# A change to a kernel

A Trainium2 kernel in raw Bass. Each change is traced through the code before it is run; then its result is given, and at the end why.

## The inputs

From the reference program:

~~~python
D_MODEL = 1024
BATCH = 1
SEQ = 256
DEPTH = 1
N_MEM = 256
D_MIX = D_MODEL
DN_HEADS = 4
DN_HEAD_DIM = 128
DN_WIDTH = DN_HEADS * DN_HEAD_DIM
CONV_WIDTH = 4
CHUNK = 64
S5_WIDTH = D_MIX - DN_WIDTH
S5_CH_PER_GROUP = 16
S5_GROUPS = S5_WIDTH // S5_CH_PER_GROUP
S5_STATE = 64
X_HEADS = 4
X_HEAD_DIM = D_MODEL // X_HEADS
D_FF = -(-8 * D_MODEL // (3 * 256)) * 256
EPS = 1e-6
OFF_Q = 0
OFF_K = OFF_Q + DN_WIDTH
OFF_V = OFF_K + DN_WIDTH
OFF_Z = OFF_V + DN_WIDTH
OFF_A = OFF_Z + DN_WIDTH
OFF_B = OFF_A + DN_HEADS
OFF_U = OFF_B + DN_HEADS
D_IN = OFF_U + S5_WIDTH
DEPTH_2 = 2
HEAD_DIM = 64
N_HEADS = D_MODEL // HEAD_DIM
N_SB_HEADS = N_HEADS // 2
N_MOBA_HEADS = N_HEADS - N_SB_HEADS
N_FOX_HEADS = N_HEADS
Q_BLOCK = 128
MOBA_BLOCK = 256
MOBA_TOPK = 3
ROPE_THETA = 10000.0
MEM_LEN = 256
XA_HEADS = 4
XA_HEAD_DIM = 64
XA_DIM = XA_HEADS * XA_HEAD_DIM
D_FF_2 = 2816
CONV_WIDTH_2 = 3
RMS_EPS = 1e-6
NEG_INF = -1e9
N_EVEN = (DEPTH_2 + 1) // 2
N_ODD = DEPTH_2 // 2
def setup_inputs(seed=0):
    out = dict(first_inputs(seed))
    for name, value in second_inputs(seed + 1).items():
        if name != "x":
            out[name + "_2"] = value
    return out
def setup_inputs(seed=0):
    import zlib
    import numpy as np
    out = dict(_drawn_inputs(seed))
    spreads = {}
    factors = {'norm_mix_g': 3.097,
     'dn_norm_g': 4.849,
     's5_a_re': 8.0,
     's5_a_im': 3.014,
     's5_b_re': 4.348,
     's5_b_im': 4.272,
     's5_c_re': 4.276,
     's5_c_im': 4.274,
     's5_log_dt': 3.15,
     's5_b_glu': 8.0,
     'norm_x_g': 8.0,
     'norm_mem_g': 8.0,
     'norm_ffn_g': 3.123,
     'norm_mix_g_2': 3.486,
     'norm_xa_g_2': 8.0,
     'norm_mem_g_2': 8.0,
     'norm_ffn_g_2': 2.951,
     'ffn_conv_b_2': 2.914,
     'final_norm_g_2': 2.791}
    for name, (base, spread) in spreads.items():
        noise = np.random.default_rng([zlib.crc32(name.encode()), seed]).standard_normal(out[name].shape)
        drawn = base * np.exp(spread * noise) if base else spread * noise
        out[name] = __import__('jax').numpy.asarray(drawn.astype(out[name].dtype))
    for name, factor in factors.items():
        out[name] = (out[name] * factor).astype(out[name].dtype)
    return out
~~~

## The kernel

This version passes the check below. Parts that the changes do not touch are left out, as marked.

~~~python
from contextlib import ExitStack
import numpy as np
import concourse.bass as bass
from concourse import mybir
P = 128
T = 256
D = 1024
KD = D // P
TT = T // P
F32, F32R, BF16, I32 = mybir.dt.float32, mybir.dt.float32r, mybir.dt.bfloat16, mybir.dt.int32
ACT = mybir.ActivationFunctionType
ALU = mybir.AluOpType
AX = mybir.AxisListType
EPS = 1e-6
NF = 22
# ... lines 16 to 21 left out
LINEARS = [
# ... lines 23 to 29 left out
FIRST, _n = {}, 0
for _name, _kind, _k, _m in LINEARS:
    FIRST[_name] = _n
# ... lines 33 to 35 left out
KIND = {name: kind for name, kind, _, _ in LINEARS}
# ... lines 37 to 53 left out
PAR, _n = {}, 0
for _name, _w in [("g_mix", 8), ("g_x", 8), ("g_mem", 8), ("g_ffn", 8), ("g_fin", 8), ("g2_mix0", 8), ("g2_mix1", 8),
# ... lines 56 to 62 stand in the diff
CON, _n = {}, 0
for _name, _w in [("ident", P), ("ones_d", P), ("ones_h", P), ("mask_le", P), ("levels", 7 * P),
# ... lines 65 to 68 left out
CON_COLS = _n
# ... lines 70 to 99 left out
class Signals:
# ... lines 101 to 103 left out
    def sem(self, label):
        if label not in self.sems:
            self.sems[label] = self.ctx.enter_context(self.nc.semaphore(label))
            self.counts[label] = 0
        return self.sems[label]
    def inc(self, label, *events, by=1):
        sem = self.sem(label)
        self.counts[label] += by
        for e in events:
            assert e not in self.events, e
            self.events[e] = (label, self.counts[label])
        return sem, by
    def at(self, event):
        if self.known is None:
            return self.sem("first_pass"), 1
        label, value = self.known[event]
        return self.sem(label), value
# ... lines 121 to 127 stand in the diff
        inc, at, last = sig.inc, sig.at, sig.last
        def sb(name, shape, dt=F32):
            return ctx.enter_context(nc.sbuf_tensor(name, shape, dt))
# ... lines 131 to 133 left out
        H = sb("h", [P, KD, T])
        AH, AL = sb("a_hi", [P, KD, T], F32R), sb("a_lo", [P, KD, T], F32R)
# ... lines 136 to 138 left out
        PARS, CONS = sb("pars", [P, PAR_COLS]), sb("cons", [P, CON_COLS])
        BFC = sb("bf_consts", [P, 2, P], BF16)
        FOX_SEL = sb("fox_selector", [P, 16], BF16)
        R, MR1, MR2 = (sb(n, [P, T])[:] for n in ("rstd", "mem_rstd1", "mem_rstd2"))
        RC = sb("rstd_cols", [P, 3, TT])
        SQ = sb("squares", [P, 2, T])
        HG = sb("gained", [P, 2, T])
        SMALL = sb("small", [P, 512])
        ARENA_COLS = 18944
        ARENA = sb("arena", [P, ARENA_COLS])
        PS = ctx.enter_context(nc.psum_tensor("banks", [P, 8, 512], F32))
        bank = [PS[:, i, :] for i in range(8)]
# ... lines 151 to 159 left out
        def par(name, i=0, rows=slice(0, P), n=1):
            return PARS[rows, PAR[name] + i:PAR[name] + i + n]
        def con(name, w=None, at_=0, rows=slice(0, P)):
            c = CON[name] + at_
            return CONS[rows, c:c + w]
        ident = con("ident", P)
        eps_c, one_c, half_pi_c = con("eps", 1), con("one", 1), con("half_pi", 1)
        def sel(h, lo, n, w=P):
# ... lines 168 to 170 left out
        A = (AH, AL)
        B = (BH, BL)
        QKV = area(0, 12, T)
        Z = area(3072, 4, T)
        U = area(4096, 4, T)
        XS = area(5120, 2, T)
# ... lines 177 to 192 left out
        SG = area(8704, 4, T)
        RN = area(16896, 2, T)
# ... lines 195 to 200 stand in the diff
        SBA, SBM = area(8192, 3, 384), area(9344, 2, 384)
        FS = area(9728, 6, T)
# ... lines 203 to 210 left out
        io_w = io["weights"]
        block = ctx.enter_context(nc.Block())
        @block.sync
# ... lines 214 to 227 stand in the diff
                    sp.wait_ge(*at(("h", "f0", 0)))
                    sp.dma_start(LATE, io["late"]).then_inc(*inc("late_landed", "late", by=16))
                    sp.dma_start(POSI, io["pos"].to_broadcast([P, T])).then_inc(*inc("pos_landed", "pos", by=16))
                if s >= RAW_SLOTS:
# ... lines 232 to 240 stand in the diff
            acc = [0]
            def acc_take(n=1):
# ... lines 243 to 251 left out
            def three(out, w, x, start, stop, weights_move=False, check=False):
                for n, (wi, xi) in enumerate(((0, 0), (0, 1), (1, 0))):
                    l, r = (x[xi], w[wi]) if weights_move else (w[wi], x[xi])
                    ins = mm(out, l, r, start=start and n == 0, stop=stop and n == 2, skip_group_check=check)
                return ins
            def blocks(s, b, n=1):
                c = slice(b * P, (b + n) * P)
# ... lines 259 to 265 stand in the diff
                for k in range(K):
                    b = m * K + k
                    s = FIRST[name] + b // 8
# ... lines 269 to 274 stand in the diff
                    if ev:
                        ins.then_inc(*inc("product_done", *ev))
            def tok_slot(name, j, x, x_ready):
# ... lines 278 to 281 left out
                for b in range(8 * j // w, 8 * (j + 1) // w):
# ... lines 283 to 285 left out
                    if nh == 0:
                        pe.wait_ge(*at(x_ready(k)))
                    for tt in range(TT):
# ... lines 289 to 293 left out
                        if ev:
                            ins.then_inc(*inc("product_done", *ev))
            tok_t = [0]
            def tok(name, x, x_ready):
                for j in range(SHAPE[name][0] * SHAPE[name][1] // 8):
                    tok_slot(name, j, x, x_ready)
# ... lines 300 to 315 stand in the diff
                    for g in range(4):
                        ins = tp(bank[3 + c][:, g * P:(g + 1) * P],
# ... lines 318 to 349 left out
            def delta_l2(i):
                if i == 0:
                    pe.wait_ge(*at(("rc", "mem1")))
# ... lines 353 to 426 left out
            for s, (name, j) in enumerate(STEPS):
                x, ready = {"w_in": (A, "x"), "m_k1": (B, "mem2b"), "m_v1": (B, "mem2b"), "m_k0": (A, "mem2a"),
# ... lines 429 to 437 left out
                    delta_gates()
                if s == BETA_AT:
# ... lines 440 to 446 stand in the diff
                    rstd_cols("mem2", MR2, bank[6])
                    rstd_cols("mem1", MR1, bank[7])
# ... lines 449 to 458 left out
            glu = lambda m: fm("glu", m, A, lambda k: ("glu_lo", "glu", k))
# ... lines 460 to 496 left out
            for i in range(4):
                pe.wait_ge(*at(("o_sq", i)))
                b = take(("on", i))
                mm(b[:, 0:T], con("ones_h", P), SQ[:, i % 2, :], start=True, stop=True).then_inc(
                    *inc("delta_pe", ("on", i)))
# ... lines 502 to 510 stand in the diff
                    if i < heads:
                        h = i
# ... lines 513 to 547 left out
            def values(tag, h, dims, v, causal, ready, probs):
                pe.wait_ge(*at(ready))
# ... lines 550 to 556 left out
                for dt in range(max(1, dims // P)):
                    for kt in range(TT):
# ... lines 559 to 562 left out
                        ins = mm(out, v[:, kt, c:c + min(dims, P)], probs(h, kt)[:, lo_t:T],
                                 start=kt == 0, stop=kt == TT - 1)
                ins.then_inc(*inc("values_done", ("o", tag, h)))
            for m in range(KD):
# ... lines 567 to 573 stand in the diff
                        for g in range(2):
                            t = acc_take()
                            out = bank[t % 2][:, 0:T]
                            slot_ready(s)
                            for k in range(KD):
                                if f == 0 and g == 0:
                                    pe.wait_ge(*at(("a_lo", tag, k)))
                                ins = three(out, blocks(s, k), pair(A, k), k == 0, k == KD - 1)
                            ins.then_inc(*inc("product_done", ("slot", s), (name, f, g)))
                            s += 1
                    if f:
                        slot_ready(s)
                        pe.wait_ge(*at(("act_lo", tag, f - 1)))
# ... lines 587 to 600 stand in the diff
                if not (name == "ab_q" and m == 4):
                    pe.wait_ge(*at(("roped", prev_rope(name, m))))
                mm(bank[3][:, 0:T], rot_m, (QF if name == "ab_q" else KF)[:, m, :], start=True,
# ... lines 604 to 613 stand in the diff
                    h = i
                    s = scores_bank(h)
# ... lines 616 to 622 left out
                    mm(s[:, T:T + P], KF[rows, tile, P:T], QF[rows, tile, P:T], start=False, stop=True,
                       skip_group_check=True).then_inc(*inc("scores_done", ("s", "sb", h)))
# ... lines 625 to 627 left out
                if 1 <= i <= 8:
# ... lines 629 to 634 left out
                    mm(s[:, T:T + P], con("n_tri", P), M[:, T:T + P], start=False, stop=True,
                       skip_group_check=True).then_inc(*inc("turned_done", ("sb_cum", h)))
            attention("moba", 8, 64, QF[:, 4:8, :], KF[:, 4:8, :], VF[:, :, 512:1024], True)
            residual("ab_o", B, lambda k: ("att_in", "sb" if k < 4 else "moba", k % 4), "xa0")
            for m in range(2):
# ... lines 640 to 651 stand in the diff
            for m in range(2):
# ... lines 653 to 659 stand in the diff
            done = [0]
            def ahead(s):
                while done[0] <= min(s + SPLIT_SLOTS - 1, SLOTS - 1):
                    n = done[0]
                    act.wait_ge(*at(("w_raw", n)))
                    if n >= SPLIT_SLOTS:
                        act.wait_ge(*at(("slot", n - SPLIT_SLOTS)))
                    do(WHI[:, n % SPLIT_SLOTS, :], RAW[:, n % RAW_SLOTS, :], ACT.Copy).then_inc(
                        *inc("w_hi_made", ("w_hi", n)))
                    done[0] += 1
            def ln_exp():
# ... lines 671 to 681 stand in the diff
                    act.wait_ge(*at(after))
                do(x[0][:, m, :], src, ACT.Copy).then_inc(*inc("input_hi", (key, tag, m)))
            def rstd(tag, dst, src=None, scale=1.0, rows=slice(0, P)):
                act.wait_ge(*at(("sum", tag, KD - 1)))
                do(dst, bank[2][:, 0:T] if src is None else src, ACT.Ln, bias=eps_c).then_inc(*inc("rstd", ("r_ln", tag)))
                act.wait_ge(*at(("r_ln", tag)))
                do(dst, dst, ACT.Exp, scale=-0.5).then_inc(*inc("rstd", ("r", tag)))
# ... lines 689 to 704 stand in the diff
            do(SMALL[:, 112:128], SMALL[:, 80:96], ACT.Sin, scale=SIN_2PI)
            do(SMALL[:, 144:160], SMALL[:, 80:96], ACT.Sin, scale=SIN_2PI / 2)
            act.wait_ge(*at("s5_abs"))
            do(SMALL[:, 128:144], SMALL[:, 96:112], ACT.Sin, scale=-SIN_2PI, bias=half_pi_c).then_inc(
                *inc("s5_act", "s5_trig"))
            act.wait_ge(*at("c_im"))
            do(CIM, CIM, ACT.Copy, scale=-1.0).then_inc(*inc("s5_act", "s5_cneg"))
            def s5_tables(n):
# ... lines 713 to 716 left out
                do(ei_, TR, ACT.Sin, scale=SIN_2PI).then_inc(*inc("s5_act", ("s5_ei", n)))
                do(er_, TR, ACT.Abs).then_inc(*inc("s5_act", ("s5_eabs", n)))
                act.wait_ge(*at(("s5_eabs", n)))
                do(er_, er_, ACT.Sin, scale=-SIN_2PI, bias=half_pi_c).then_inc(*inc("s5_act", ("s5_e", n)))
            def conv_first(c):
                act.wait_ge(*at(("xs", c)))
                do(QKV[:, c, :], XS[:, c % 2, :], ACT.Copy, scale=par("conv_w", 36 + c)).then_inc(
# ... lines 724 to 727 left out
            def tok_out(name, nh, dst, i):
                w = min(SHAPE[name][1], 4) * P
                for tt in range(TT):
                    act.wait_ge(*at((name, nh, tt)))
                    t = ACC_OF[name] + 2 * nh + tt
                    do(dst[:, tt, nh * w:(nh + 1) * w], bank[t % 2][:, 0:w], ACT.Copy, scale=RC[:, i, tt:tt + 1]).then_inc(
# ... lines 734 to 743 left out
            def delta_l2_squares(i):
# ... lines 745 to 748 left out
                do(XS, QKV[:, 2 * i:2 * i + 2, :], ACT.Square).then_inc(*inc("delta_act", ("qk_sq", i)))
            def delta_l2_norm(i):
# ... lines 751 to 753 left out
                do(RN, turn[("l2", i)][0].rearrange("p (a b) -> p a b", a=2), ACT.Ln, bias=eps_c, scale=-1.0).then_inc(
                    *inc("delta_act", ("free", ("l2", i))))
                act.wait_ge(*last("delta_act"))
                do(RN, RN, ACT.Exp, scale=-0.5).then_inc(*inc("delta_act", ("rn", i)))
# ... lines 758 to 782 left out
            def delta_rhs():
                for half in range(2):
# ... lines 785 to 787 left out
                    for i in range(4):
                        h, c = 2 * half + i // 2, i % 2
                        ins = do(RHS[:, 2 * h + c, :], b[:, i * P:(i + 1) * P], ACT.Copy,
                                 scale=SMALL[:, 420 + 8 * c + 4 + h:420 + 8 * c + 5 + h])
                    ins.then_inc(*inc("delta_act", ("rhs", half), ("free", ("vt", half))))
                act.wait_ge(*at("kt"))
                for h in range(4):
                    ins = do(KDEC[:, h, :], turn["kt"][0][:, h * P:(h + 1) * P], ACT.Copy,
                             scale=SMALL[:, 436 + h:437 + h])
# ... lines 797 to 852 left out
            def glu_out(m):
# ... lines 854 to 856 left out
                do(SG[:, m, :], bank[t % 2][:, 0:T], ACT.Sigmoid,
                   bias=par("b_glu", m)).then_inc(*inc("delta_act", ("sg", m), ("acc", t)))
# ... lines 859 to 902 left out
            def attention(tag, heads, dims, causal, out0=0):
                ln_exp()
                for i in range(heads + 4):
                    if i >= 4:
                        values_hi(tag, i - 4, dims, out0)
                    if i < heads:
# ... lines 909 to 912 left out
                        for tt in range(TT):
                            keys = (tt + 1) * P if causal else T
                            o = 448 + 8 * (h % 2)
                            do(PROB[:, h % 2, tt, 0:keys], scores_bank(h)[:, tt * T:tt * T + keys], ACT.Exp,
                               bias=SMALL[:, o + tt:o + tt + 1], accum_out=SMALL[:, o + 2 + tt:o + 3 + tt]).then_inc(
# ... lines 918 to 930 left out
            def values_hi(tag, h, dims, out0):
# ... lines 932 to 936 left out
                src = bank[6 + grp % 2][:, 0:n * T].rearrange("p (a b) -> p a b", a=n)
                do(BH[:, out0 + grp * n:out0 + (grp + 1) * n, :], src, ACT.Copy).then_inc(
# ... lines 939 to 943 left out
            def ffn(name, tag, tag_next, conv=None):
                silu_set()
                s = FIRST[name]
                for f in range(NF + 1):
                    if f < NF:
                        for g in range(2):
                            ahead(s)
                            s += 1
                            if conv is not None:
                                act.wait_ge(*at(("fs", tag, f, g)))
                                if f >= 2:
                                    act.wait_ge(*at(("fa", tag, f - 2)))
                                do(FC[:, 2 * (f % 2) + g, :], FS[:, 2 * (f % 3) + g, :], ACT.Identity,
                                   scale=par(f"cw{conv}", 88 + g * NF + f), bias=par(f"cb{conv}", g * NF + f)).then_inc(
                                    *inc("ffn_conv_first", ("fc", tag, f, g)))
                        buf = FS[:, 2 * (f % 3), :] if conv is None else FC[:, 2 * (f % 2), :]
                        act.wait_ge(*at(("fs", tag, f, 0) if conv is None else ("fcv", tag, f, 0)))
                        do(buf, buf, ACT.Silu).then_inc(*inc("ffn_silu", ("silu", tag, f)))
                    if f:
                        ahead(s)
                        s += 1
                    if f < NF:
                        act.wait_ge(*at(("fa", tag, f)))
                        if f >= 3:
# ... lines 968 to 983 stand in the diff
            act.wait_ge(*last("rope_act"))
            do(COS, COS, ACT.Sin, scale=-1.0, bias=half_pi_c).then_inc(*inc("rope_act", "cos"))
            plain("ab_q")
# ... lines 987 to 989 left out
            for i in range(8 + 4):
                if 2 <= i < 10:
                    h = i - 2
                    act.wait_ge(*at(("sb_arg", h)))
                    do(SBA[:, h % 3, :], SBA[:, h % 3, :], ACT.Exp).then_inc(*inc("sb_act", ("sb_a", h)))
                if i < 8:
# ... lines 996 to 1002 left out
                    do(a, a, ACT.Exp, scale=-1.0).then_inc(*inc("sb_act"))
                    act.wait_ge(*last("sb_act"))
                    do(a, a, ACT.Ln, bias=one_c).then_inc(*inc("sb_act", ("sb_ln", h)))
# ... lines 1006 to 1019 left out
            do(CK[0:96, :], CK[0:96, :], ACT.Exp, scale=-1.0).then_inc(*inc("rope_act"))
            act.wait_ge(*last("rope_act"))
            do(CK[0:96, :], CK[0:96, :], ACT.Ln, bias=one_c[0:96, :]).then_inc(*inc("rope_act", "fox_ln"))
# ... lines 1023 to 1030 left out
        def _(dve):
            v = nc.vector
            done = [0]
            def ahead(s):
                while done[0] <= min(s + SPLIT_SLOTS - 1, SLOTS - 1):
                    n = done[0]
                    if not lo_on_pool(n):
                        dve.wait_ge(*at(("w_hi", n)))
                        v.tensor_tensor(WLO[:, n % SPLIT_SLOTS, :], RAW[:, n % RAW_SLOTS, :],
                                        WHI[:, n % SPLIT_SLOTS, :].bitcast(F32), ALU.subtract).then_inc(
                            *inc("w_lo_made", ("w_lo", n)))
                    done[0] += 1
            def step(ins, *events, label="vector_step"):
                ins.then_inc(*inc(label, *events))
                dve.wait_ge(*last(label))
            def gain(tag, m, src, g, ready=None):
                if ready:
                    dve.wait_ge(*at(ready))
                if ("hg_used", tag, m) in hg_before:
                    dve.wait_ge(*at(hg_before["hg_used", tag, m]))
                v.tensor_scalar(HG[:, m % 2, :], src, par(g, m), None, ALU.mult).then_inc(
                    *inc("gained", ("hg", tag, m)))
            def lo(tag, m, x, src, key=("a_hi", "a_lo")):
                dve.wait_ge(*at((key[0], tag, m)))
                v.tensor_tensor(x[1][:, m, :], src, x[0][:, m, :].bitcast(F32), ALU.subtract).then_inc(
                    *inc("input_lo", (key[1], tag, m)))
            def prepare(tag, x, src, g, ready):
                for m in range(KD + 1):
                    if m < KD:
                        gain(tag, m, src[:, m, :], g, ready)
                    if m:
                        lo(tag, m - 1, x, HG[:, (m - 1) % 2, :])
# ... lines 1063 to 1068 stand in the diff
            turns, _, sin_, cos_, sinh_ = (SMALL[:, 80 + 16 * i:96 + 16 * i] for i in range(5))
            a_re, a_im = par("a_re", n=16), par("a_im", n=16)
            dve.wait_ge(*at("s5_dt"))
            step(v.tensor_tensor(th, a_im, dt, ALU.mult))
            step(v.tensor_scalar(f, th, 1.0 / TWO_PI, ROUND, ALU.mult, ALU.add))
# ... lines 1074 to 1107 left out
            def s5_input_matrix():
# ... lines 1109 to 1117 left out
                v.tensor_tensor(w[1], w[1], w[3], ALU.add).then_inc(*inc("vector_step", "s5_bb"))
# ... lines 1119 to 1164 left out
            def w_in_out(m):
                dve.wait_ge(*at(("w_in", m)))
                t = ACC_OF["w_in"] + m
                if m < 4:
                    dst, ev = U[:, m, :], ("u", m)
                elif m < 16:
                    dst, ev = XS[:, m % 2, :], ("xs", m - 4)
                elif m < 20:
                    dst, ev = Z[:, m - 16, :], ("z", m - 16)
# ... lines 1174 to 1181 left out
            def cols(tag, i, b=bank[2]):
                dve.wait_ge(*at(("rc_ps", tag)))
                v.tensor_copy(RC[:, i, :], b[:, T:T + 64].rearrange("p (a b) -> p a b", a=2)[:, :, 0]).then_inc(
                    *inc("rstd_cols", ("rc", tag)))
# ... lines 1186 to 1205 left out
                step(v.tensor_scalar(GATE[0:4, 0, :], GATE[0:4, 0, :], par("dt_bias", rows=slice(0, 4)), 0.0,
                                     ALU.add, ALU.max))
# ... lines 1208 to 1368 left out
            for i in range(4):
                dve.wait_ge(*at(("orn", i)))
                step(v.scalar_tensor_tensor(OT[:, i, :], OT[:, i, :], par("dn_g"), ORN[:, i % 2, :], ALU.mult, ALU.mult),
                     ("o_n", i), label="delta_vec")
                v.tensor_tensor(OT[:, i, :], OT[:, i, :], Z[:, i, :], ALU.mult).then_inc(
                    *inc("delta_vec", ("o_n2", i)))
            for m in range(4):
# ... lines 1376 to 1381 stand in the diff
                    ahead(FIRST[name] + (m * K + K - 1) // 8)
                    t = ACC_OF[name] + m
                    dve.wait_ge(*at((name, m)))
                    step(v.tensor_tensor(H[:, m, :], H[:, m, :], acc_bank(t), ALU.add),
# ... lines 1386 to 1392 stand in the diff
                    if i < heads:
                        h = i
# ... lines 1395 to 1417 left out
            def values_lo(tag, h, dims, out0):
# ... lines 1419 to 1424 left out
                src = bank[6 + grp % 2][:, 0:n * T].rearrange("p (a b) -> p a b", a=n)
                v.tensor_tensor(BL[:, s, :], src, BH[:, s, :].bitcast(F32), ALU.subtract).then_inc(
# ... lines 1427 to 1437 left out
            def ffn(name, tag, tag_next, g_next, conv=None):
# ... lines 1439 to 1441 left out
                for f in range(NF + 1):
                    if f < NF:
                        for g in range(2):
# ... lines 1445 to 1450 left out
                            v.tensor_tensor(x, acc_bank(t), R[:], ALU.mult).then_inc(
                                *inc("ffn_scaled", ("fs", tag, f, g), ("acc", t)))
                            t += 1
                            if conv is not None:
# ... lines 1455 to 1458 left out
                                v.scalar_tensor_tensor(c[:, 2:T], x[:, 0:T - 2], par(f"cw{conv}", g * NF + f),
                                                       c[:, 2:T], ALU.mult, ALU.add).then_inc(
# ... lines 1461 to 1468 left out
                        src = (FS[:, 2 * (f % 3), :], FS[:, 2 * (f % 3) + 1, :]) if conv is None else \
                            (FC[:, 2 * (f % 2), :], FC[:, 2 * (f % 2) + 1, :])
                        v.tensor_tensor(FA[:, f % 2, :], src[0], src[1], ALU.mult).then_inc(
                            *inc("ffn_act", ("fa", tag, f)))
                    if f:
                        ahead(s)
                        s += 1
                    if f < NF:
# ... lines 1477 to 1484 stand in the diff
                        gain(tag_next, m, H[:, m, :], g_next)
                        if m:
# ... lines 1487 to 1501 stand in the diff
            step(v.tensor_scalar(RT, POSF, 1.0 / TWO_PI, ROUND, ALU.mult, ALU.add))
            step(v.tensor_scalar(RT, RT, ROUND, None, ALU.subtract))
# ... lines 1504 to 1525 stand in the diff
                if i < 8:
                    h = i
# ... lines 1528 to 1534 left out
                if 1 <= i <= 8:
                    h = i - 1
                    dve.wait_ge(*at(("sb_cum", h)))
                    v.scalar_tensor_tensor(SBA[:, h % 3, :], scores_bank(h)[:, 0:384], 0.0, sb_neg,
                                           ALU.min, ALU.add).then_inc(*inc("sb_vec", ("sb_arg", h)))
                if i >= 5:
                    values_lo("sb", i - 5, 64, 0)
            attention("moba", 8, 64, True, 4)
            residual("ab_o", "xa0", "g2_xa0")
            plain("m_q0", QF, "xa0", 0.125)
# ... lines 1545 to 1551 stand in the diff
            dve.wait_ge(*at(("fox_f", 0)))
            step(v.tensor_tensor(CQ[0:96, :], acc_bank(ACC_OF["fox_f"])[0:96, :], R[0:96, :], ALU.mult),
                 ("acc", ACC_OF["fox_f"]))
            step(v.tensor_scalar(CQ[0:96, :], CQ[0:96, :], par("fox_b", rows=slice(0, 96)), None, ALU.add), "fox_x")
# ... lines 1556 to 1563 left out
            step(v.tensor_tensor(CQ[0:96, :], CQ[0:96, :], CB[0:96, 0, :], ALU.subtract))
            v.tensor_copy(CB[32:64, 0, :], CQ[32:64, :])
            step(v.tensor_copy(CB[64:96, 0, :], CQ[64:96, :]))
# ... lines 1567 to 1572 stand in the diff
            plain("m_q1", QF, "xa1", 0.125)
            attention("xa1", 4, 64, False)
            residual("m_o1", "f2", "g2_ffn1")
            ffn("ffn2", "f2", "fin2", None, conv=1)
            dve.wait_ge(*at(("r", "fin2")))
            for m in range(KD):
                v.scalar_tensor_tensor(H[:, m, :], H[:, m, :], par("g2_fin", m), R[:], ALU.mult, ALU.mult).then_inc(
                    *inc("h_made", ("out", m)))
        @block.gpsimd
        def _(pool):
            g = nc.gpsimd
            pool.wait_ge(*at("cons"))
# ... lines 1585 to 1596 left out
            for s in range(SLOTS):
# ... lines 1598 to 1610 left out
                if s - 1 in BACK_AT:
# ... lines 1612 to 1614 left out
                    g.tensor_tensor(XI, XI, QB, ALU.add).then_inc(*inc("pool_step", ("s5_x", n)))
# ... lines 1616 to 1653 left out
def prev_rope(name, m):
    return (name, m - 1) if m > 4 else ("ab_q", 7)
ACC_OF, _n = {}, 0
for _name, _kind, _k, _m in LINEARS:
# ... lines 1658 to 1672 stand in the diff
    if _i >= 2:
        hg_before["hg_used", _t, _m] = ("a_lo", *_seq[_i - 2])
# ... lines 1675 to 1691 left out
def kernel(**inputs):
# ... lines 1693 to 1695 left out
    w_in = a["w_in"][0]
# ... lines 1697 to 1746 left out
    cons, late = constants()
# ... lines 1748 to 1755 left out
    def built(known):
        nc = bacc.Bacc("TRN2", target_bir_lowering=False, num_devices=1)
        io = {n: nc.dram_tensor(f"in_{n}", x.shape, mybir.dt.from_np(x.dtype), kind="ExternalInput").ap()
              for n, x in arrays.items()}
        io["out"] = nc.dram_tensor("out_h", (P, KD, T), F32, kind="ExternalOutput").ap()
# ... lines 1761 to 1766 left out
~~~

## The check

Each version is built for the chip and then run in the instruction-level simulator with its race detector on. The run must end, and the outputs must be finite and agree with the reference within bounds. A version can fail by a data race, a semaphore race, a deadlock, NaN or inf, wrong values, a read of memory that it has not written, or a refusal by the build. The simulator fills memory that was never written with NaN and refuses most reads of bytes that still belong to an earlier tile.

## Change 1, to the kernel above

~~~diff
--- before.py
+++ after.py
@@ -56,7 +56,8 @@
                   ("g2_xa0", 8), ("g2_xa1", 8), ("g2_mem0", 8), ("g2_mem1", 8), ("g2_ffn0", 8), ("g2_ffn1", 8),
                   ("g2_fin", 8), ("conv_w", 48), ("dn_g", 1), ("a_re", 16), ("a_im", 16), ("log_dt", 16), ("s5_d", 4),
                   ("b_glu", 4), ("cw0", 3 * 44), ("cw1", 3 * 44), ("cb0", 44), ("cb1", 44), ("a_log", 1),
-                  ("dt_bias", 1), ("fox_b", 1)]:
+                  ("dt_bias", 1), ("fox_b", 1),
+                  ("g_both", 8)]:
     PAR[_name] = _n
     _n += _w
 PAR_COLS = _n
@@ -121,7 +122,12 @@
     def last(self, label):
         return self.sem(label), self.counts[label]
 def lo_on_pool(s):
-    return s % 2 == 1 if FIRST["w_in"] < s < FIRST["glu"] else s % 3 == 2
+    if s < FIRST["glu"]:
+        return s % 2 == 1
+    for name in ("ffn0", "ffn1", "ffn2"):
+        if FIRST[name] <= s < FIRST[name] + 3 * NF:
+            return (s - FIRST[name]) % 3 == 2
+    return s % 3 == 2
 def build(nc, io, known):
     with ExitStack() as ctx:
         sig = Signals(nc, ctx, known)
@@ -195,6 +201,7 @@
         ORN = area(9728, 2, T)
         E1 = XS.rearrange("p a b -> p (a b)").rearrange("p (a b) -> p a b", a=4)
         GATE = sb("gates", [P, 2, T])
+        SS = GATE[:, 0, :]
         QF, KF, VF = area(0, KD, T), area(2048, KD, T), area(4096, TT, D)
         PROB = area(6144, 2, 2, T)
         PROBT = area(7168, 2, 2, T)
@@ -214,14 +221,15 @@
         def _(sp):
             sp.dma_start(PARS[:], io["pars"]).then_inc(*inc("pars_landed", "pars", by=16))
             sp.dma_start(H[:], io["x"]).then_inc(*inc("x_landed", "x", by=16))
-            sp.dma_start(CONS[:], io["cons"]).then_inc(*inc("cons_landed", "cons", by=16))
             for s in range(SLOTS):
-                if s == 2:
+                if s == 1:
+                    sp.dma_start(CONS[:], io["cons"]).then_inc(*inc("cons_landed", "cons", by=16))
+                if s == 3:
                     sp.dma_start(BRE, io["b_re"]).then_inc(*inc("b_re_landed", "b_re", by=16))
                     sp.dma_start(BIM, io["b_im"]).then_inc(*inc("b_im_landed", "b_im", by=16))
                     sp.dma_start(CRE, io["c_re"]).then_inc(*inc("c_re_landed", "c_re", by=16))
                     sp.dma_start(CIM, io["c_im"]).then_inc(*inc("c_im_landed", "c_im", by=16))
-                if s == 4:
+                if s == 5:
                     sp.dma_start(MEM1, io["mem1"]).then_inc(*inc("mem1_landed", "mem1", by=16))
                     sp.dma_start(MEM2, io["mem2"]).then_inc(*inc("mem2_landed", "mem2", by=16))
                 if s == FIRST["ffn0"] + 8:
@@ -232,9 +240,11 @@
                     sp.wait_ge(*at(("w_lo", s - RAW_SLOTS)))
                 sp.dma_start(RAW[:, s % RAW_SLOTS, :], io_w[s]).then_inc(
                     *inc(f"w_landed{s % RAW_SLOTS}", ("w_raw", s), by=16))
-            sp.wait_ge(*at(("out", KD - 1)))
-            sp.dma_start(io["out"], H[:]).then_inc(*inc("out_stored", "stored", by=16))
-            sp.wait_ge(*at("stored"))
+            for c in range(2):
+                m = slice(c * KD // 2, (c + 1) * KD // 2)
+                sp.wait_ge(*at(("out", m.stop - 1)))
+                sp.dma_start(io["out"][:, m, :], H[:, m, :]).then_inc(*inc("out_stored", ("stored", c), by=16))
+            sp.wait_ge(*at(("stored", 1)))
         @block.tensor
         def _(pe):
             mm, tp = nc.tensor.matmul, nc.tensor.transpose
@@ -259,7 +269,7 @@
                 return WHI[:, s % SPLIT_SLOTS, c], WLO[:, s % SPLIT_SLOTS, c]
             def pair(x, k, cols=slice(0, T)):
                 return x[0][:, k, cols], x[1][:, k, cols]
-            def fm(name, m, x, x_ready):
+            def fm(name, m, x, x_ready, sums=None):
                 K = SHAPE[name][0]
                 t = acc_take()
                 out = bank[t % 2][:, 0:T]
@@ -269,6 +279,8 @@
                     if b % 8 == 0:
                         slot_ready(s)
                     if m == 0:
+                        if sums:
+                            sums(k)
                         pe.wait_ge(*at(x_ready(k)))
                     ins = three(out, blocks(s, b % 8), pair(x, k), k == 0, k == K - 1)
                     ev = ([("slot", s)] if b % 8 == 7 else []) + ([(name, m)] if k == K - 1 else [])
@@ -300,16 +312,18 @@
             def mean_square(tag, m, out=None):
                 pe.wait_ge(*at(("sq", tag, m)))
                 ins = mm(bank[2][:, 0:T] if out is None else out, con("ones_d", P), SQ[:, sq_slot(tag, m), :],
-                         start=m == 0 and tag != "mem1", stop=m == KD - 1, skip_group_check=out is not None)
+                         start=m == 0 and tag != "mem1", stop=m == KD - 1,
+                         skip_group_check=tag in ("mem1", "mem2"))
                 ins.then_inc(*inc("sums_done", ("sum", tag, m)))
             def rstd_cols(tag, src, b=bank[2]):
                 pe.wait_ge(*at(("r", tag)))
                 for tt in range(TT):
                     ins = tp(b[:, T + 32 * tt:T + 32 * tt + 32], src[0:32, tt * P:tt * P + P], ident[0:32, 0:32])
                 ins.then_inc(*inc("sums_done", ("rc_ps", tag)))
-            pe.wait_ge(*at("cons"))
-            for m in range(KD):
-                mean_square("x", m)
+            def whole_mean_square(tag):
+                pe.wait_ge(*at(("ssq", tag, KD - 1)))
+                mm(bank[2][:, 0:T], con("ones_d", P), SS, start=True, stop=True).then_inc(
+                    *inc("sums_done", ("sum", tag, KD - 1)))
             def s5_turn():
                 pe.wait_ge(*at("s5_bb"))
                 for c in range(2):
@@ -440,7 +454,11 @@
                     delta_betas()
                 if s == KK_AT:
                     delta_kk()
-                (fm if KIND[name] == "fm" else tok_slot)(name, j, x, lambda k: ("a_lo", ready, k))
+                if s == 0:
+                    pe.wait_ge(*at("cons"))
+                    fm(name, j, x, lambda k: ("a_lo", ready, k), lambda k: mean_square("x", k))
+                else:
+                    (fm if KIND[name] == "fm" else tok_slot)(name, j, x, lambda k: ("a_lo", ready, k))
                 if s == 2:
                     s5_turn()
                 if s == 17:
@@ -502,9 +520,7 @@
             def residual(name, x, x_ready, tag):
                 for m in range(KD):
                     fm(name, m, x, x_ready)
-                    if m:
-                        mean_square(tag, m - 1)
-                mean_square(tag, KD - 1)
+                whole_mean_square(tag)
             residual("w_out", B, lambda k: ("mix_lo", "mix", k), "xa")
             def attention(tag, heads, dims, q, k, v, causal, bias=False):
                 for i in range(heads + 3):
@@ -567,7 +583,7 @@
                 fm("x_q", m, A, lambda k: ("a_lo", "xa", k))
             attention("xa", 4, 256, QF, K1, V1, False)
             residual("x_o", B, lambda k: ("att_in", "xa", k), "f0")
-            def ffn(name, tag, tag_next):
+            def ffn(name, tag):
                 s = FIRST[name]
                 for f in range(NF + 1):
                     if f < NF:
@@ -587,14 +603,15 @@
                         for m in range(KD):
                             ins = three(bank[4 + m // 2][:, m % 2 * T:m % 2 * T + T], blocks(s, m),
                                         pair(B, (f - 1) % 3), f == 1 and m % 2 == 0, f == NF, check=True)
-                        ins.then_inc(*inc("product_done", ("slot", s), (name, "down", f - 1)))
+                            if f == NF and m % 2 and m < KD - 1:
+                                ins.then_inc(*inc("product_done", (name, "bank", m // 2)))
+                        ins.then_inc(*inc("product_done", ("slot", s), (name, "down", f - 1),
+                                                      *([(name, "bank", 3)] if f == NF else [])))
                         s += 1
-                for m in range(KD):
-                    mean_square(tag_next, m)
-            ffn("ffn0", "f0", "fin1")
-            for m in range(KD):
-                mean_square("mx0", m)
-            rstd_cols("mx0", R)
+            ffn("ffn0", "f0")
+            def sums_mx0(k):
+                mean_square("fin1", k)
+                mean_square("mx0", k, bank[3][:, 0:T])
             def rope(name, m):
                 pe.wait_ge(*at((name, "scaled", m)))
                 pe.wait_ge(*at("late"))
@@ -604,10 +621,11 @@
                    stop=True).then_inc(*inc("rope_done", ("rope", name, m)))
             for name in ("ab_q", "ab_k"):
                 for m in range(KD):
-                    fm(name, m, A, lambda k: ("a_lo", "mx0", k))
+                    fm(name, m, A, lambda k: ("a_lo", "mx0", k), sums_mx0 if name == "ab_q" else None)
                     if m >= 5:
                         rope(name, m - 1)
                 rope(name, 7)
+            rstd_cols("mx0", R)
             tok("ab_v", A, lambda k: ("a_lo", "mx0", k))
             for i in range(8 + 3):
                 if i < 8:
@@ -640,12 +658,13 @@
                 fm("m_q0", m, A, lambda k: ("a_lo", "xa0", k))
             attention("xa0", 4, 64, QF, KM[:, 0, :, :], VM[:, 0, :, :], False)
             residual("m_o0", B, lambda k: ("att_in", "xa0", k), "f1")
-            ffn("ffn1", "f1", "mx1")
-            rstd_cols("mx1", R)
+            ffn("ffn1", "f1")
             for name in ("fox_q", "fox_k"):
                 for m in range(KD):
-                    fm(name, m, A, lambda k: ("a_lo", "mx1", k))
+                    fm(name, m, A, lambda k: ("a_lo", "mx1", k),
+                       (lambda k: mean_square("mx1", k)) if name == "fox_q" else None)
             fm("fox_f", 0, A, lambda k: ("a_lo", "mx1", k))
+            rstd_cols("mx1", R)
             tok("fox_v", A, lambda k: ("a_lo", "mx1", k))
             attention("fox", 16, 64, QF, KF, VF, True, bias=True)
             residual("fox_o", B, lambda k: ("att_in", "fox", k), "xa1")
@@ -653,7 +672,9 @@
                 fm("m_q1", m, A, lambda k: ("a_lo", "xa1", k))
             attention("xa1", 4, 64, QF, KM[:, 1, :, :], VM[:, 1, :, :], False)
             residual("m_o1", B, lambda k: ("att_in", "xa1", k), "f2")
-            ffn("ffn2", "f2", "fin2")
+            ffn("ffn2", "f2")
+            for m in range(KD):
+                mean_square("fin2", m)
         @block.scalar
         def _(act):
             do = nc.scalar.activation
@@ -671,11 +692,12 @@
                 act.preload_act_table_set("natural_log_exp_and_others")
             def silu_set():
                 act.preload_act_table_set("silu_and_others")
-            def square(tag, m, src, ready):
+            def square(tag, m, src, ready, scale=1.0):
                 act.wait_ge(*at(ready))
                 if ("sq_used", tag, m) in sq_before:
                     act.wait_ge(*at(sq_before["sq_used", tag, m]))
-                do(SQ[:, sq_slot(tag, m), :], src, ACT.Square).then_inc(*inc("squares", ("sq", tag, m)))
+                dst = SS if m == 0 and tag in SUMMED else SQ[:, sq_slot(tag, m), :]
+                do(dst, src, ACT.Square, scale=scale).then_inc(*inc("squares", ("sq", tag, m)))
             def hi(tag, m, x, src, ready, after=None, key="a_hi"):
                 act.wait_ge(*at(ready))
                 if after:
@@ -689,16 +711,19 @@
             def step(ins):
                 ins.then_inc(*inc("scalar_step"))
                 act.wait_ge(*last("scalar_step"))
+            ln_exp()
             act.wait_ge(*at("pars"))
-            act.wait_ge(*at("cons"))
             do(SMALL[:, 0:16], par("log_dt", n=16), ACT.Exp).then_inc(*inc("s5_act", "s5_dt"))
             do(SMALL[0:4, 504:505], par("a_log", rows=slice(0, 4)), ACT.Exp).then_inc(*inc("s5_act", "exp_a_log"))
             for m in range(KD):
                 square("x", m, H[:, m, :], "x")
                 hi("x", m, A, HG[:, m % 2, :], ("hg", "x", m))
+                if m == 4:
+                    act.wait_ge(*at("cons"))
+                    ahead(-2)
+            ahead(-1)
+            rstd("x", R)
             ahead(0)
-            ln_exp()
-            rstd("x", R)
             silu_set()
             act.wait_ge(*at("s5_turns"))
             do(SMALL[:, 96:112], SMALL[:, 80:96], ACT.Abs).then_inc(*inc("s5_act", "s5_abs"))
@@ -968,16 +993,20 @@
                             act.wait_ge(*at((name, "down", f - 3)))
                         do(BH[:, f % 3, :], FA[:, f % 2, :], ACT.Copy).then_inc(*inc("ffn_act_hi", ("act_hi", tag, f)))
                 for m in range(KD):
-                    square(tag_next, m, H[:, m, :], ("h", tag_next, m))
-                    if tag_next not in ("fin1", "fin2"):
+                    if tag_next == "mx0":
+                        square("fin1", m, H[:, m, :], ("h", tag_next, m))
+                        square("mx0", m, H[:, m, :], ("h", tag_next, m), par("g_fin", m))
+                    else:
+                        square(tag_next, m, H[:, m, :], ("h", tag_next, m))
+                    if tag_next != "fin2":
                         hi(tag_next, m, A, HG[:, m % 2, :], ("hg", tag_next, m))
                 ln_exp()
-                rstd(tag_next, R)
-            ffn("ffn0", "f0", "fin1")
-            for m in range(KD):
-                square("mx0", m, H[:, m, :], ("h", "mx0", m))
-                hi("mx0", m, A, HG[:, m % 2, :], ("hg", "mx0", m))
-            rstd("mx0", R)
+                rstd("fin1" if tag_next == "mx0" else tag_next, MR1 if tag_next == "mx0" else R)
+            ffn("ffn0", "f0", "mx0")
+            act.wait_ge(*at("mx0_arg"))
+            do(MR2, MR2, ACT.Ln, bias=eps_c).then_inc(*inc("rstd", "mx0_ln"))
+            act.wait_ge(*at("mx0_ln"))
+            do(MR2, MR2, ACT.Exp, scale=-0.5).then_inc(*inc("rstd", "mx0_second"))
             act.wait_ge(*at("rope_arg"))
             do(SIN, RT, ACT.Sin).then_inc(*inc("rope_act", "sin"))
             do(COS, RT, ACT.Abs).then_inc(*inc("rope_act"))
@@ -1063,6 +1092,7 @@
             def acc_bank(t):
                 return bank[t % 2][:, 0:T]
             dve.wait_ge(*at("pars"))
+            v.tensor_tensor(par("g_both", n=8), par("g_fin", n=8), par("g2_mix0", n=8), ALU.mult)
             prepare("x", A, H, "g_mix", "x")
             ahead(0)
             dt, er, th, f, fr = (SMALL[:, 16 * i:16 * i + 16] for i in range(5))
@@ -1376,6 +1406,13 @@
                 lo("mix", 4 + m, B, YS[:, m, :], ("mix_hi", "mix_lo"))
             for m in range(4):
                 lo("mix", m, B, OT[:, m, :], ("mix_hi", "mix_lo"))
+            def square_sum(tag, m):
+                if m:
+                    dve.wait_ge(*at(("sq", tag, m)))
+                    if m > 1:
+                        dve.wait_ge(*at(("ssq", tag, m - 1)))
+                    v.tensor_tensor(SS, SS, SQ[:, sq_slot(tag, m), :], ALU.add).then_inc(
+                        *inc("squares_summed", ("ssq", tag, m)))
             def residual(name, tag, g):
                 K, M = SHAPE[name]
                 for m in range(KD):
@@ -1386,7 +1423,9 @@
                          ("h", tag, m), ("acc", t), label="h_made")
                     gain(tag, m, H[:, m, :], g)
                     if m:
+                        square_sum(tag, m - 1)
                         lo(tag, m - 1, A, HG[:, (m - 1) % 2, :])
+                square_sum(tag, KD - 1)
                 lo(tag, KD - 1, A, HG[:, (KD - 1) % 2, :])
             def attention(tag, heads, dims, causal, out0=0):
                 for i in range(heads + 5):
@@ -1477,8 +1516,9 @@
                         dve.wait_ge(*at(("act_hi", tag, f)))
                         v.tensor_tensor(BL[:, f % 3, :], FA[:, f % 2, :], BH[:, f % 3, :].bitcast(F32),
                                         ALU.subtract).then_inc(*inc("ffn_act_lo", ("act_lo", tag, f)))
-                dve.wait_ge(*at((name, "down", NF - 1)))
                 for m in range(KD):
+                    if m % 2 == 0:
+                        dve.wait_ge(*at((name, "bank", m // 2)))
                     step(v.tensor_tensor(H[:, m, :], H[:, m, :], bank[4 + m // 2][:, m % 2 * T:m % 2 * T + T], ALU.add),
                          ("h", tag_next, m), label="h_made")
                     if g_next:
@@ -1487,15 +1527,11 @@
                             lo(tag_next, m - 1, A, HG[:, (m - 1) % 2, :])
                 if g_next:
                     lo(tag_next, KD - 1, A, HG[:, (KD - 1) % 2, :])
-            ffn("ffn0", "f0", "fin1", None)
+            ffn("ffn0", "f0", "mx0", "g_both")
             dve.wait_ge(*at(("r", "fin1")))
-            for m in range(KD):
-                step(v.scalar_tensor_tensor(H[:, m, :], H[:, m, :], par("g_fin", m), R[:], ALU.mult, ALU.mult),
-                     ("h", "mx0", m), label="h_made")
-                gain("mx0", m, H[:, m, :], "g2_mix0")
-                if m:
-                    lo("mx0", m - 1, A, HG[:, (m - 1) % 2, :])
-            lo("mx0", KD - 1, A, HG[:, (KD - 1) % 2, :])
+            dve.wait_ge(*at(("sum", "mx0", KD - 1)))
+            step(v.tensor_tensor(MR2, MR1, bank[3][:, 0:T], ALU.mult))
+            step(v.tensor_tensor(MR2, MR2, MR1, ALU.mult), "mx0_arg")
             dve.wait_ge(*at("pos"))
             step(v.tensor_copy(POSF, POSI))
             step(v.tensor_scalar(POSF, POSF, con("inv_freq", 1), None, ALU.mult))
@@ -1504,22 +1540,27 @@
             step(v.scalar_tensor_tensor(POSF, RT, -6.28125, POSF, ALU.mult, ALU.add))
             step(v.scalar_tensor_tensor(RT, RT, -(TWO_PI - 6.28125), POSF, ALU.mult, ALU.add))
             step(v.tensor_scalar(RT, RT, 3.1415925, -3.1415925, ALU.min, ALU.max), "rope_arg")
-            cols("mx0", 0)
+            dve.wait_ge(*at("mx0_second"))
+            v.tensor_tensor(R, MR1, MR2, ALU.mult).then_inc(*inc("vector_step", ("r", "mx0")))
             def rope(name, m):
                 x = (QF if name == "ab_q" else KF)[:, m, :]
                 dve.wait_ge(*at(("rope", name, m)))
+                dve.wait_ge(*at("cos"))
                 step(v.tensor_tensor(POSF, bank[3][:, 0:T], SIN, ALU.mult), label="rope_vec")
                 step(v.tensor_tensor(x, x, COS, ALU.mult), label="rope_vec")
                 v.tensor_tensor(x, x, POSF, ALU.add).then_inc(*inc("rope_vec", ("roped", (name, m))))
             dve.wait_ge(*at(("r", "mx0")))
-            dve.wait_ge(*at("cos"))
             for name, dst, scale in (("ab_q", QF, 0.125), ("ab_k", KF, 1.0)):
                 for m in range(KD):
                     ahead(FIRST[name] + m)
                     scaled(name, m, dst[:, m, :], R[:], scale)
+                    if name == "ab_q":
+                        step(v.scalar_tensor_tensor(H[:, m, :], H[:, m, :], par("g_fin", m), MR1, ALU.mult, ALU.mult),
+                             label="h_made")
                     if m >= 5:
                         rope(name, m - 1)
                 rope(name, 7)
+            cols("mx0", 0)
             tok_slots("ab_v")
             dve.wait_ge(*at("late"))
             for i in range(8 + 5):
@@ -1545,7 +1586,6 @@
             attention("xa0", 4, 64, False)
             residual("m_o0", "f1", "g2_ffn0")
             ffn("ffn1", "f1", "mx1", "g2_mix1", conv=0)
-            cols("mx1", 0)
             plain("fox_q", QF, "mx1", 0.125)
             plain("fox_k", KF, "mx1")
             ahead(FIRST["fox_f"])
@@ -1567,6 +1607,7 @@
             step(v.tensor_tensor(CQ[64:96, :], CQ[64:96, :], CB[64:96, 0, :], ALU.subtract))
             step(v.tensor_copy(CB[64:96, 0, :], CQ[64:96, :]))
             step(v.tensor_scalar(CB[0:96, 1, :], CB[0:96, 0, :], -1.0, None, ALU.mult), "fox_c")
+            cols("mx1", 0)
             tok_slots("fox_v")
             attention("fox", 16, 64, True)
             residual("fox_o", "xa1", "g2_xa1")
@@ -1658,15 +1699,21 @@
     ACC_OF[_name] = _n
     _n += max(2, _m // 2) if _kind == "tok" else 2 * NF if _kind == "ffn" else _m
 def sq_slot(tag, m):
-    return {"mem2": 0, "mem1": 1}.get(tag, m % 2)
+    return {"mem2": 0, "mem1": 1, "fin1": 0, "mx0": 1}.get(tag, m % 2)
+SUMMED = ("xa", "f0", "xa0", "f1", "xa1", "f2")
 sq_before, hg_before = {}, {}
-_tags = ["xa", "f0", "fin1", "mx0", "xa0", "f1", "mx1", "xa1", "f2", "fin2"]
 _seq = [("x", m) for m in range(KD)] + [(t, m) for m in range(KD) for t in ("mem2", "mem1")]
-_seq += [(t, m) for t in _tags for m in range(KD)]
-for _i, (_t, _m) in enumerate(_seq):
-    if _i >= 2:
-        _p = _seq[_i - 2]
-        sq_before["sq_used", _t, _m] = ("on", 2 + _m) if _t == "xa" and _m < 2 else ("sum", _p[0], _p[1])
+for _tag in ("xa", "f0", "mx0", "xa0", "f1", "mx1", "xa1", "f2", "fin2"):
+    _seq += [(t, m) for m in range(KD) for t in (("fin1", "mx0") if _tag == "mx0" else (_tag,))]
+_reader = {}
+for _t, _m in _seq:
+    _sum = ("sum", _t, KD - 1 if _t in SUMMED else _m)
+    if (_t, _m) == ("xa", 0):
+        _reader.update({0: ("on", 2), 1: ("on", 3)})
+    _buf = "summed" if _t in SUMMED and _m == 0 else sq_slot(_t, _m)
+    if _buf in _reader:
+        sq_before["sq_used", _t, _m] = _reader[_buf]
+    _reader[_buf] = _sum if _t not in SUMMED or _m == 0 else ("ssq", _t, _m)
 _tags = ["x", "mem2b", "mem2a", "mem1", "xa", "f0", "mx0", "xa0", "f1", "mx1", "xa1", "f2"]
 _seq = [(t, m) for t in _tags for m in range(KD)]
 for _i, (_t, _m) in enumerate(_seq):
~~~

### Trace

1. The diff in its order.
 - `g_both`: 8 more columns of PARS. `lo_on_pool`: a new split of low halves between Pool and Vector.
 - `SS = GATE[:, 0, :]`: a running sum of squares.
 - Sync queue: CONS is loaded at s == 1, the S5 and memory loads move one slot later, and the output goes in two halves.
 - `fm` gains `sums`, called inside the m == 0 column. `mean_square` changes its group check. `whole_mean_square` is new, on bank 2.
 - The eight "x" sums leave the head of the PE queue and go inside the first `w_in` product.
 - `residual` and `ffn` on PE: one sum per residual, and a (name, "bank", i) event per bank pair. The mx0 sums go to bank 3.
 - `rstd_cols` for mx0 and mx1 move later.
 - ScalarE: `square` gets a scale and the SS destination. The first loop gets `ahead(-2)` at m == 4, then `ahead(-1)`, `rstd`, `ahead(0)`. The mx0 rstd is formed in MR2.
 - VectorE: the `g_both` product, `square_sum`, per-bank waits, H scaled during ab_q, and `cols` moved.
 - Tables: `sq_slot`, `SUMMED`, and a rebuilt `sq_before`.

2. `g_both`. `v.tensor_tensor(par("g_both", n=8), par("g_fin", n=8), par("g2_mix0", n=8), ALU.mult)` follows the wait on "pars", so the DMA no longer writes these columns. It carries no increment. Its reader is `gain("mx0", ...)` on the same engine. The Trainium skill, on VectorE, says a same-engine read-after-write is unsafe between consecutive operations and that one intervening operation or a semaphore removes the staleness. Closed: between the two, Vector's `step` calls increment a semaphore and wait for it.

3. SS and the summed tags, for tag xa. ACT writes SS at m = 0. `square_sum(tag, 1)` waits ("sq", xa, 1), a later count on "squares" than m = 0, and adds SQ slot 1. m = 2 waits ("ssq", xa, 1). m = 7 ends with ("ssq", xa, 7), on which `whole_mean_square` waits. Reuse: `_reader["summed"]` is ("sum", xa, 7), so square(f0, 0) waits for the matmul. SQ slot 1 at m = 3 waits ("ssq", xa, 1), issued in Vector's iteration m = 2, before ("sq", xa, 3) is asked for. Does it cycle? No: sq(m) needs ssq(m-2), which needs sq(m-2). Closed. GATE's old readers lie before the w_out product that feeds ("h", xa, 0); some stand in omitted lines.

4. Down-projection banks. At f == NF, m = 1, 3, 5 increment (name, "bank", 0..2), and m = 7 carries bank 3. Vector reads bank 4 + m // 2 after that bank's last matmul, while PE's down product writes higher banks only. Each of the four banks is complete when released. Closed.

5. The start of the kernel, ACT side. SQ is `sb("squares", [P, 2, T])`, and `sq_slot("x", m)` is m % 2. The table loop for `_seq` starting with ("x", 0):
 - x,0: buffer 0, no reader yet, no wait; `_reader[0] = ("sum", "x", 0)`.
 - x,1: buffer 1, no wait; `_reader[1] = ("sum", "x", 1)`.
 - x,2: buffer 0 is in `_reader`, so `sq_before["sq_used", "x", 2] = ("sum", "x", 0)`.
 - x,3 waits ("sum", x, 1); x,4 waits ("sum", x, 2); x,7 waits ("sum", x, 5).
 ACT therefore issues squares 0 and 1 with their `hi`, then stops in `square("x", 2, ...)` until PE has finished sum x,0.

6. Who makes that sum now? The removed lines were `pe.wait_ge(*at("cons"))` and eight `mean_square("x", m)`, which needed no weights. Now at s == 0 PE waits "cons" and calls `fm(name, j, x, ..., lambda k: mean_square("x", k))`. With m = 0, k = 0, b = 0 the printed order is `if b % 8 == 0: slot_ready(s)`, then `sums(k)`, then `pe.wait_ge(*at(x_ready(k)))`, then `three`. The sum of k = 0 stands behind `slot_ready(0)`.

7. What does `slot_ready(0)` need? Its body is left out. `three` reads `WHI[:, s % SPLIT_SLOTS, c]` and `WLO` right after it, and nothing else printed in `fm` waits for ("w_hi", 0) or ("w_lo", 0). Does the verdict hang on that body? Take the kindest case, in which it lets `sums(0)` through. The k = 0 product must still wait for slot 0's halves before k = 1, and `sums(1)` comes after that product in the in-order queue. Square x,3 needs sum x,1. So the question is only whether slot 0 is split before square x,3.

8. Who produces ("w_hi", 0)? Only ACT's `ahead`, by `do(WHI[...], RAW[...], ACT.Copy)`. In the first loop it is first called under `if m == 4:`, after square x,4 and `hi` x,4; square x,4 is itself behind squares 2 and 3. Before this loop ACT issues `ln_exp()` and the two exponentials, with no split. Vector and Pool only make the low half, and Vector waits ("w_hi", n) to do so.

9. The cycle:
 - ACT at square x,2 waits for ("sum", x, 0) on PE (or, in the kindest case, at x,3 for sum x,1).
 - PE at `slot_ready(0)` waits for w_hi 0 and w_lo 0.
 - w_hi 0 is an instruction later on ACT's own queue, and w_lo 0 follows w_hi 0.
 Could CONS or a DMA break it? CONS is issued at s == 1, after the unguarded load of slot 0, so "cons" arrives; the x input arrives too. Vector makes HG 0, HG 1 and a_lo x,0, then meets the missing a_hi for x,2. Neither helps. The Trainium skill describes ScalarE as a strict FIFO, so the copy cannot pass the blocked square.

10. Remaining places, briefly. The mx0 sums interleave banks 2 and 3 with acc bank 0 or 1, so no open group shares a bank. Square mx0,m with fixed slots 0 and 1 waits the previous sum of that slot. By then weight slots are split well ahead of use, and the ffn tail's `ahead(s)` calls run before the squares, so the same shape need not cycle there. The output halves wait m = 3 and m = 7, and the final wait is for the total of both stores.

11. Weighing. The start-up cycle sits in the first product and depends on no timing: PE needs the split weights, ACT splits them only after square x,4, and that square needs a sum queued on PE behind those weights. Nothing found in the other hunks comes earlier. The forecast is that the run stops for ever near its beginning, with ScalarE and TensorE waiting on each other.

Verdict before the run: it deadlocks (chance of passing: 4 in 100).

### Result

The version deadlocked.

~~~text
DeadlockException: Deadlock detected!
simulate(): machine quiescent with 20 timeline(s) still parked — deadlock:
  core 0 I-11158: parked on SemWait { wait: SyncWait { sync_type: semaphore, id: 123, ant_name: Some("sums_done"), wait_mode: sem_ge_imm, wait_value: Some(1), wait_reg: None }, receive_overhead_ns: 8 }
  core 0 I-14052: parked on SemWait { wait: SyncWait { sync_type: semaphore, id: 154, ant_name: Some("input_hi"), wait_mode: sem_ge_imm, wait_value: Some(3), wait_reg: None }, receive_overhead_ns: 7 }
  core 0 I-17583: parked on SemWait { wait: SyncWait { sync_type: semaphore, id: 121, ant_name: Some("w_hi_made"), wait_mode: sem_ge_imm, wait_value: Some(2), wait_reg: None }, receive_overhead_ns: 35 }
[cut]
~~~

## Trying a fix

Steps 5 to 9 found this cycle: `sums_done` value 1 is square x,2 waiting for sum x,0. `input_hi` value 3 is Vector at `lo("x", 2)`, and `w_hi_made` value 2 is likely Pool, awaiting slot 1. Vector splits w_lo 0 only after `prepare("x")`, so all eight sums must precede the product.

~~~diff
--- before.py
+++ after.py
@@ -457,7 +457,7 @@
                 if s == 0:
                     pe.wait_ge(*at("cons"))
-                    fm(name, j, x, lambda k: ("a_lo", ready, k), lambda k: mean_square("x", k))
-                else:
-                    (fm if KIND[name] == "fm" else tok_slot)(name, j, x, lambda k: ("a_lo", ready, k))
+                    for k in range(KD):
+                        mean_square("x", k)
+                (fm if KIND[name] == "fm" else tok_slot)(name, j, x, lambda k: ("a_lo", ready, k))
                 if s == 2:
                     s5_turn()
~~~

The x sums need only cons and squares, so ScalarE passes all eight squares, splits its slots and feeds Vector's `prepare`; slot 0 then becomes ready. The later `sums` callers keep their place, since the ffn tail splits the next slot first. Remaining risks are `ahead(-2)` against the left-out slot counts, and a hidden race around SS in GATE, bank 3 or the moved `cols`. None was found in the printed lines. Chance of passing: 77 in 100.

The patched version passed the check.

The run confirms that the eight x sums ahead of the product clear the hang; no chip run was made. The patch cures it but gives up the x sums' place inside the product. "so all eight sums must precede the product" is false: splitting slot 0 on ScalarE before square x,2 and on Vector before `lo("x", 2)` would cut both cycles. Even with the splits left where they are, `prepare("x")` needs squares up to x,7, which waits for sum x,5, so sums x,6 and x,7 need not precede the product. "likely Pool" rests on left-out lines. No hunk was tested alone.

## Why change 1 failed

The deciding rule comes from the code: a wait on an in-order queue must not need work that stands later on a queue blocked by that same wait. PE's first product needs both halves of slot 0, so whatever is queued behind it waits on both producers. Before the change the x sums stood ahead of every weight wait and needed only CONS and the squares, so neither producer could be held up.

A chip would hang too: the Trainium skill, on the tensor engine, gives ScalarE and VectorE strict FIFO queues and keeps matmuls in program order. A chip run was not made.

The trace in hindsight. Steps 5 to 9 decided it. Step 9, "Vector makes HG 0, HG 1 and a_lo x,0, then meets the missing a_hi for x,2", is short: a_lo x,1 and the gains x,2 and x,3 come first, since hi x,1 is issued. Step 9 also missed a second cycle, as Vector's own w_lo 0 stood behind `prepare`. Step 3, "sq(m) needs ssq(m-2)", fails for xa at m = 2, which waits ("on", 2); it holds from m = 3. Step 10, "waits the previous sum of that slot", fails at m = 0: square mx0,0 waits ("ssq", "f0", 7), a Vector read of slot 1; it holds from m = 1. Step 1's "event per bank pair" is wrong: each event releases one bank, which holds a pair of m values, as step 4 has it.

Step 7 rested on the left-out `slot_ready` and argued both cases; `sums_done` unmet at 1 settles the first. "Thousands of operations" in step 2 is too high: Vector's compute instructions between number in the hundreds; "split well ahead of use" in step 10 is a guess; the patched version passes with those places unchanged.

To carry over. When work that needed no weights is moved behind a weight-slot wait on PE, check on each queue that splits that slot (ScalarE, and Vector or Pool for the low half) whether the split is issued before the first wait that depends on the moved work.
